# A change to a kernel

A Trainium2 kernel in raw Bass. Each change is traced through the code before it is run; then its result is given, and at the end why.

## The inputs

From the reference program:

~~~python
D_MODEL = 1024
BATCH = 1
SEQ = 512
DEPTH = 4
CTX_LEN = 256
GRID_W = 64
N_MIXERS = 3
EPS = 1e-6
GDN_HEAD_DIM = 128
GDN_QK_HEADS = D_MODEL // GDN_HEAD_DIM
GDN_V_HEADS = 2 * GDN_QK_HEADS
GDN_KEY_DIM = GDN_QK_HEADS * GDN_HEAD_DIM
GDN_VAL_DIM = GDN_V_HEADS * GDN_HEAD_DIM
GDN_CONV_DIM = 2 * GDN_KEY_DIM + GDN_VAL_DIM
GDN_IN_DIM = GDN_CONV_DIM + GDN_VAL_DIM + 4 * GDN_V_HEADS
GDN_CONV_WIDTH = 4
GDN_CHUNK = 64
LRU_WIDTH = D_MODEL
LRU_BLOCKS = 8
LRU_BLOCK = LRU_WIDTH // LRU_BLOCKS
LRU_CONV_WIDTH = 4
LRU_C = 8.0
ATT_HEAD_DIM = 64
ATT_Q_HEADS = D_MODEL // ATT_HEAD_DIM
ATT_KV_HEADS = ATT_Q_HEADS // 4
ATT_GROUP = ATT_Q_HEADS // ATT_KV_HEADS
ATT_Q_DIM = ATT_Q_HEADS * ATT_HEAD_DIM
ATT_KV_DIM = ATT_KV_HEADS * ATT_HEAD_DIM
ATT_IN_DIM = 2 * ATT_Q_DIM + 2 * ATT_KV_DIM
ATT_WINDOW = 128
ATT_BLOCK = 128
ROPE_BASE = 10000.0
N_GDN_LAYERS = (DEPTH + 2) // 3
N_LRU_LAYERS = (DEPTH + 1) // 3
N_ATT_LAYERS = DEPTH // 3
~~~

The reference program's inputs, by name, type and shape:

~~~text
x: float32 [1, 512, 1024]
c: float32 [1, 1024]
ctx: float32 [1, 256, 1024]
c_ctx: float32 [1024]
ada_w: float32 [4, 1024, 3072]
ada_b: float32 [4, 3072]
norm_pre: float32 [4, 1024]
norm_post: float32 [4, 1024]
gdn_w_in: float32 [2, 1024, 6208]
gdn_conv_w: float32 [2, 4, 4096]
gdn_a_log: float32 [2, 2, 16]
gdn_dt_bias: float32 [2, 2, 16]
gdn_g_norm: float32 [2, 128]
gdn_w_out: float32 [2, 2048, 1024]
lru_w_in: float32 [1, 1024, 2048]
lru_conv_w: float32 [1, 4, 1024]
lru_conv_b: float32 [1, 1024]
lru_w_ra: float32 [1, 2, 8, 128, 128]
lru_b_ra: float32 [1, 2, 1024]
lru_w_ri: float32 [1, 2, 8, 128, 128]
lru_b_ri: float32 [1, 2, 1024]
lru_lam: float32 [1, 2, 1024]
lru_w_out: float32 [1, 1024, 1024]
att_w_in: float32 [1, 1024, 2560]
att_sinks: float32 [1, 16]
att_w_out: float32 [1, 1024, 1024]
~~~

## The kernel

This version passes the check below. Parts that the changes do not touch are left out, as marked.

~~~python
from contextlib import ExitStack
import numpy as np
import concourse.bass as bass
from concourse import mybir
F32 = mybir.dt.float32
U32 = mybir.dt.uint32
BF16 = mybir.dt.bfloat16
ACT = mybir.ActivationFunctionType
ALU = mybir.AluOpType
AX = mybir.AxisListType
ds = bass.ds
D = 1024
# ... lines 13 to 16 left out
NT = T // P
# ... lines 18 to 20 left out
PARTS = ((0, CTX), (CTX, T))
GH = 8
# ... lines 23 to 25 left out
AKV, AGRP, AHD, WIN = 4, 4, 64, 128
# ... lines 27 to 67 left out
        self.sem, self.base = entry
        self.per, self.step, self.n = per, step, 0
        entry[1] += loops * per * step
    def at(self, h, k=None):
        k = self.per if k is None else k
        return h * (self.per * self.step) + (self.base + k * self.step)
# ... lines 74 to 83 left out
def build(nc, a):
    ctx = ExitStack()
    with ctx:
# ... lines 87 to 106 left out
        env.ps = ctx.enter_context(nc.psum_tensor("ps", [P, 8, 512], F32))
# ... lines 108 to 117 left out
        for l in range(LAYERS_RUN):
# ... lines 119 to 121 left out
            elif l % 3 == 1:
# ... lines 123 to 152 left out
def carve(env, specs):
    o, out = 0, {}
    for name, shape, *count in specs:
        n = int(np.prod(shape))
        views = []
        for _ in range(count[0] if count else 1):
# ... lines 159 to 161 left out
            elif len(shape) == 3:
# ... lines 163 to 172 left out
def start_phase(env):
# ... lines 174 to 218 left out
    def scalar(act):
# ... lines 220 to 223 left out
        act.copy(env.stat[:, 0, 0:16], c).then_inc(act_s.sem, 1)
# ... lines 225 to 236 left out
def ada_phase(env):
# ... lines 238 to 272 left out
    def scalar(act):
        with act.Fori(0, DEPTH) as h:
            for c in range(NCH):
                act.wait_ge(used.sem, used.at(h, c + 1))
                act.wait_ge(summed.sem, summed.at(h, c + 1 - 2))
                act.copy(v.part[:, c % 2], env.ps[:, c % 2, :]).then_inc(kept.sem, 1)
# ... lines 279 to 305 left out
def norm_phase(env, l):
# ... lines 307 to 340 left out
    def tensor(pe):
        pe.wait_ge(dv.sem, dv.at(0))
        for k in range(KD):
            for s, (t0, t1) in enumerate(((0, CT), (CT, NT))):
                if k >= 2:
                    pe.wait_ge((ev_c, ev_l)[s].sem, (ev_c, ev_l)[s].at(0, k - 1))
                for t in range(t0, t1):
# ... lines 348 to 351 left out
def project(pe, env, slot, banks):
    for b, (t0, t1) in zip(banks, PARTS):
        for k in range(KD):
            mm = pe.matmul(env.ps[:, b, 0:t1 - t0], env.W[:, slot, k, :], env.hT[:, k, t0:t1],
                           start=(k == 0), stop=(k == KD - 1))
    return mm
def ones_sum(pe, env, src, banks):
    for b, (t0, t1) in zip(banks, PARTS):
        mm = pe.matmul(env.ps[:, b, 0:t1 - t0], env.ones, src[:, t0:t1], start=True, stop=True)
    return mm
PADW = T + 6
PAD_AT = (2, 4 + CTX)
CONVW = T + 2
def conv(dve, acc, pad, w, sig, h):
    dve.tensor_scalar(acc[:, 0:CONVW], pad[:, 0:CONVW], w(0), None, ALU.mult).then_inc(sig.sem, 1)
    dve.wait_ge(sig.sem, sig.next(h))
    for j in range(1, 4):
        dve.scalar_tensor_tensor(acc[:, 0:CONVW], pad[:, j:j + CONVW], w(j), acc[:, 0:CONVW],
                                 ALU.mult, ALU.add).then_inc(sig.sem, 1)
        dve.wait_ge(sig.sem, sig.next(h))
class Seq:
    def __init__(self, env, name, keys, step=1, inner=None):
        if name not in env.counted:
            sem = env.ctx.enter_context(env.nc.semaphore(name))
            env.counted[name] = [sem, step]
            env.raised.append((sem, step))
        entry = env.counted[name]
        self.name, self.keys = name, list(keys)
        self.sem, self.base, self.step, self.n = entry[0], entry[1], step, 0
        self.place = {key: i for i, key in enumerate(self.keys)}
        self.units = {key[0] for key in self.keys} if inner is None else set(inner)
        entry[1] += step * len(self.keys)
    def at(self, *key):
        if key not in self.place:
            assert key[0] not in self.units, (self.name, key)
            return self.base
        return self.base + self.step * (self.place[key] + 1)
    def up(self, *key):
        assert self.keys[self.n] == key, (self.name, self.keys[self.n], key)
# ... lines 391 to 398 stand in the diff
BESIDE_E = {8: (0, 2, 4, 6, 8), 16: (0, 1, 2, 3, 8)}
COST = {"E": (0.5, 0.15, 0.15, 0.15), "0": (1,) * 8, "1": (2,) * 8, "G": (0.52,) * 3, "t": (0.26,) * 3, "k": (0.26,) * 3}
def fill_plan(last):
    plan, done, uses, before, last_in = {}, {}, [], {}, {}
    for n in range(-2, GU + 1):
        unit, tile = 0 <= n + 1 < GU, n < 2 * GH - 2
        fresh = unit and n >= 0
        short = last and n % 2 == 1
        steps, bank = [], 6
        def add(use, b, lo=0, hi=None):
            cost = COST[use[0]] if use[0] in COST else COST[use[1]] if use[0] in "XVZ" else ((1,), (2,))[int(use[1])]
            hi = len(cost) if hi is None else hi
            if lo == 0:
                before[n, use] = (b, last_in.get(b))
                last_in[b] = (n, use)
            first = max(CT, lo) if use == "G0" and short else lo
            steps.extend((use, i, len(cost), cost[i]) for i in range(first, hi))
        order = (["X1"] if short else ["X0", "X1"]) * tile
        wide = ["V0", "V1"] * fresh + ["Z0"] * (fresh and not last)
        order += (["o1"] if last else ["o0", "o1"]) * (0 <= n - 1 < GU)
        if unit:
            beside = order.pop(0) if tile else wide.pop(0)
            parts = BESIDE_E[8 if beside[1] == "0" else 16]
            for i in range(4):
                add(f"E{i}", bank)
                add(beside, 13 - bank, parts[i], parts[i + 1])
        order += wide
        if n == -2:
            order = ["X0", "X1", "V0", "V1"] + ["Z0"] * (not last) + ["Z1", "x0", "x1"]
        for use in order:
            add(use, bank)
            bank = 13 - bank
        normed = (["x1"] if short else ["x0", "x1"]) * (tile and n > -2)
        at = 0
        for use in normed:
            if fresh and last:
                add("Z1", bank, at, at + 3 - len(normed))
# ... lines 436 to 440 left out
        small = ["G0", "G1"] * tile + ["k0", "k1"] * (tile and n % 2) + ["t0", "t1"] * unit
        for i, use in enumerate(small):
# ... lines 443 to 449 left out
        evenly = sum(step[3] for step in steps if step[0][0] != "t") - sum(FILL[:2])
        share = max(evenly / sum(FILL[2:]), 0.5) + 0.001
        spent, goal, at = 0.0, 0.0, 0
        for p in range(POS):
            goal += 99 if p == POS - 1 else FILL[p] if p < 2 else FILL[p] * share
            here = []
            least = (lambda use: FIRST[use]) if n == -2 else (lambda use: AFTER.get(use[0], 0))
# ... lines 457 to 465 left out
def gdn_phase(env, l, j):
# ... lines 467 to 471 left out
    v = carve(env, [("pad", (2, PADW)), ("acc", (2, CONVW)), ("q", (T,)), ("k", (T,)), ("kS", (T,)), ("sq", (T,)),
                    ("vtok", (NT, P)), ("ktok", (NT, P)), ("sz", (2, T)), ("KK", (NT, P)), ("QK", (NT, P)),
                    ("OT", (2, T)), ("S", (2, P)), ("R", (2, P)), ("V", (2, P)), ("VK", (2, P)), ("offneg", (P,)),
                    ("NAT", (NT, P), 2), ("MF", (NT, P), 2), ("MT", (NT, P), 2), ("QKD", (NT, P), 4),
                    ("Xb", (NT, P), 2), ("NATb", (NT, P), 2), ("Mb", (NT, P), 2), ("MTb", (NT, P), 2), ("NLOb", (NT, P), 2), ("nidb", (P,)),
                    ("ELb", (T,)), ("ERb", (T,)), ("capb", (2, P)), ("table", (3 * NT * 2, 16))])
    XLb, NLLb = ([flat(t).bitcast(BF16)[:, i * T:(i + 1) * T].rearrange("p (c n) -> p c n", c=NT) for t in v.MF] for i in range(2))
    NAT, MF, MT, Xb, NATb, Mb, MTb = v.NAT, v.MF, v.MT, v.Xb, v.NATb, v.Mb, v.MTb
    QKD = [[v.QKD[2 * u + d] for d in range(2)] for u in range(2)]
    qdw = env.W[:, 3:6].rearrange("p a b c -> p (a b c)").rearrange("p (i c n) -> p i c n", i=4, c=NT)
    QD = [[qdw[:, 2 * u + d] for d in range(2)] for u in range(2)]
    plan, done, uses, before = fill_plan(last)
    U = range(GU)
    SLOTS = range(-2, GU + 1)
    TILES = range(-2, 2 * GH - 2)
    BOTH = range(2)
    seq = lambda name, keys, step=1: Seq(env, "gdn_" + name, keys, step)
    t_w = seq("t_w", [("w",)], 16)
    t_ld = seq("t_ld", [(k,) for k in ("dt0", "dt1", "al0", "al1")], 16)
    t_set = seq("t_set", [(k,) for k in ("sgn", "neg", "zero", "wpad", "r1", "r0f", "r0b", "pad", "xb0", "xb1", "el", "er", "erm0", "erm1", "off", "nid",
                                         "capf", "capb", "hot0", "hot1")])
    t_pad = seq("t_pad", [("w",)])
    t_mm = seq("t_mm", [(k,) for k in ("rows", "turn", "total")])
    t_dve = seq("t_dve", [(k,) for k in ("z0", "z1", "abs", "pos", "sp", "g", "gcf", "gcb", "lnb", "hi", "r1", "mid", "r2", "low", "tok0", "tok1",
                                         "kd0", "kd1", "kt0", "kt1", "neg")])
    t_act = seq("t_act", [(k,) for k in ("al", "e1", "l1", "eg", "neg0", "neg1", "kdec", "dch0", "dch1")])
    t_row = seq("t_row", [(d, k) for d in BOTH for k in range(7)], 16)
    wx = seq("w_x", [(n,) for n in TILES], 16)
    wv = seq("w_v", [(m,) for m in U], 16)
    wz = seq("w_z", [(m,) for m in U], 16)
    el = seq("el", [(m, i) for m in U for i in range(6)], 16)
    eg = seq("eg", [(m, d) for m in U for d in BOTH], 16)
    st = seq("st", [(m,) for m in U], 16)
    ad = Seq(env, "gdn_fill_done", uses, inner=range(GU - 2))
    aev = Seq(env, "gdn_fill_kept", uses, inner=range(GU - 2))
    natd = seq("nat", [(m, d) for m in U for d in BOTH])
    natb = seq("natb", [(m, d) for m in U for d in BOTH])
    nlo = seq("nlo", [(m, d, k) for m in U for d in BOTH for k in ("rest", "mid", "low")])
    minit = seq("minit", [(m, d, k) for m in U for d in BOTH for k in "mt"])
    inx = seq("inx", [(m, lv, d) for m in U for lv in range(LEVELS) for d in BOTH])
# ... lines 512 to 520 stand in the diff
    convx = seq("convx", [(n, i) for n in TILES for i in range(4)])
    convv = seq("convv", [(m, i) for m in U for i in range(4)])
    sx = seq("silu_x", [(n, i) for n in TILES for i in range(1 if last and n % 2 else 0, 2)])
    sv = seq("silu_v", [(m, i) for m in U for i in range(2)])
    sqx = seq("sqx", [(n,) for n in TILES])
    xrs = seq("x_rs", [(n,) for n in TILES])
    nrm = seq("nrm", [(n,) for n in TILES])
    kkn = seq("kkn", [(h,) for h in range(GH)])
    ksd = seq("ks", [(h,) for h in range(GH)])
    rks = seq("rks", [(m, s, d) for m in U for s in range(1, NT) for d in BOTH])
    rr = seq("rr", [(m, s, d) for m in U for s in range(1, NT) for d in BOTH])
    rv = seq("rv", [(m, s, d) for m in U for s in range(NT) for d in BOTH])
    out_at = lambda s: not last or s >= CT
    rve = seq("rve", [(m, s, d, k) for m in U for s in range(NT) for d in BOTH for k in "kv" if (s < NT - 1 if k == "k" else out_at(s))])
    ro = seq("ro", [(m, s, d) for m in U for s in range(NT) for d in BOTH])
    rue = seq("rue", [(m, s, d, k) for m in U for s in range(NT) for d in BOTH for k in "so" if (s < NT - 1 if k == "s" else out_at(s))])
    osq = seq("osq", [(m,) for m in U])
    ors = seq("o_rs", [(m,) for m in U])
    og = seq("og", [(m, i) for m in U for i in range(2)])
    ZC, KC_, QC, VC = 4096, 1024, 0, 2048
    BW = [1, 0] + list(range(NT - 1, CT - 1, -1))
    def chunk(d, s):
        return s if d == 0 else BW[s]
    first_seen = {}
    for s_ in range(NT):
        for d_ in BOTH:
            first_seen.setdefault(chunk(d_, s_), (s_, d_))
    def half_cols(t, s, par):
        return t.rearrange("p c (b two s) -> p c b two s", two=2, s=s)[:, :, :, par, :]
    def sc_col(kind, c, m, d):
        return v.table[:, (kind * NT + c) * 2 + d, m:m + 1]
    def unit(d, c):
        return env.ps[:, 2 * d + c // 3, (c % 3) * P:(c % 3 + 1) * P]
    def both_banks(d):
        return env.ps[:, 2 * d:2 * d + 2, 0:384]
    def halves(t):
        return t.rearrange("p (i c) n -> p i (c n)", i=2)
# ... lines 558 to 563 left out
    R0, R1, R2, R3, R4, R5 = (flat(t) for t in (MF[0], MF[1], MT[0], MT[1], NAT[0], NAT[1]))
# ... lines 565 to 573 left out
    def sync(sp):
# ... lines 575 to 608 left out
        for n in SLOTS:
# ... lines 610 to 618 left out
            if n + 1 in TILES:
# ... lines 620 to 630 left out
    def tensor(pe):
        ps = env.ps
        pe.wait_ge(t_pad.sem, t_pad.at("w"))
        project(pe, env, 4, (0, 1)).then_inc(*t_mm.up("rows"))
        def table(p):
# ... lines 636 to 646 left out
            if p == POS - 1:
                pe.wait_ge(t_act.sem, t_act.at("dch1"))
                pe.wait_ge(t_dve.sem, t_dve.at("neg"))
        def fill(n, use, i, steps):
            m, part = max(n + 1, 0), int(use[1])
            b, prev = before[n, use]
            t0, t1 = PARTS[part % 2]
# ... lines 654 to 666 left out
            elif use[0] in "XVZ":
# ... lines 668 to 671 left out
                mm = pe.matmul(ps[:, b, 0:t1 - t0], env.W[:, slot, i, :], env.hT[:, i, t0:t1], start=(i == 0), stop=(i == KD - 1))
            elif use[0] in "ox":
# ... lines 674 to 677 left out
                mm = pe.matmul(ps[:, b, 0:t1 - t0], env.ones, v.sq[:, t0:t1], start=True, stop=True)
            else:
                c = 3 * part + i
                o = ps[:, b, cols(i)]
                if use[0] == "G":
# ... lines 683 to 685 left out
                elif use[0] == "k":
# ... lines 687 to 693 left out
        def levels(m, p, sides=BOTH):
            if p == 2:
                for d in BOTH:
                    pe.wait_ge(natb.sem, natb.at(m, d))
                    pe.wait_ge(mtf.sem, mtf.at(m - 1, d))
# ... lines 699 to 705 left out
            elif p < 15 and p % 2:
                lv = (p - 1) // 2
                s = 1 << lv
                for d in BOTH:
                    pe.wait_ge(inm.sem, inm.at(m, lv - 1, d, "t"))
                    mcol = half_cols(Mb[d], s, d)
                    for c in range(NT):
                        mm = pe.matmul(ps[:, 2 * d, c * 64:(c + 1) * 64].rearrange("p (b s) -> p b s", s=s),
                                       NATb[d][:, c], mcol[:, c], start=True, stop=True)
                    mm.then_inc(*inx.up(m, lv, d))
            elif p < 15:
                lv = (p - 2) // 2
                s = 1 << lv
                for d in BOTH:
                    pe.wait_ge(inxe.sem, inxe.at(m, lv, d))
                    xcol = half_cols(Xb[d], s, d)
                    tcol = half_cols(MTb[d], s, 1 - d)
                    for c in range(NT):
                        pe.matmul(ps[:, 2 * d + 1, c * 64:(c + 1) * 64].rearrange("p (b s) -> p b s", s=s),
                                  MTb[d][:, c], xcol[:, c], start=True, stop=True)
                        mm = pe.matmul(ps[:, 2 * d, c * 64:(c + 1) * 64].rearrange("p (b s) -> p b s", s=s),
                                       Xb[d][:, c], tcol[:, c], start=True, stop=True)
                    mm.then_inc(*iny.up(m, lv, d))
            elif p == 15:
                for d in BOTH:
                    pe.wait_ge(inm.sem, inm.at(m, LEVELS - 1, d, "t"))
                    pe.wait_ge(nlo.sem, nlo.at(m, d, "low"))
                    for c in range(NT):
                        for i, part in enumerate((NATb[d][:, c], v.NLOb[d][:, c], NLLb[d][:, c], v.nidb)):
                            pe.matmul(unit(d, c), part, Mb[d][:, c], start=(i == 0), stop=False)
                        mm = pe.matmul(unit(d, c), env.identb[:], env.identb[:], start=False, stop=True)
                    mm.then_inc(*rf.up(m, "r0", d))
            elif p == 16:
                for d in BOTH:
                    pe.wait_ge(xlo.sem, xlo.at(m, d))
                    for c in range(NT):
# ... lines 742 to 753 stand in the diff
                c = chunk(d, s)
                if p % 3 == 0:
                    pe.wait_ge(rue.sem, rue.at(m, s - 1, d, "o" if out_at(s - 1) else "s"))
                    pe.wait_ge(ksd.sem, ksd.at(m // 2))
                    pe.matmul(ps[:, 4 + d, 0:P], v.kS[:, cols(c)], v.S[:, d], start=True, stop=True).then_inc(*rks.up(m, s, d))
                elif p % 3 == 1:
                    if s == 0:
                        pe.wait_ge(mtf.sem, mtf.at(m, d))
                        pe.wait_ge(aev.sem, aev.at(m - 1, "t1"))
                        pe.wait_ge(rue.sem, rue.at(m - 1, NT - 1, d, "o"))
                    else:
                        pe.wait_ge(rr.sem, rr.at(m, s, d))
                    pe.matmul(ps[:, 4 + d, P:2 * P], MT[d][:, c], v.R[:, d] if s else v.vtok[:, c],
                              start=True, stop=True).then_inc(*rv.up(m, s, d))
                else:
                    pe.wait_ge(rve.sem, rve.at(m, s, d, "v" if out_at(s) else "k"))
                    if s < NT - 1:
                        if s == 0:
                            pe.wait_ge(aev.sem, aev.at(m // 2 * 2 - 1, "k1"))
                        mm = pe.matmul(ps[:, 4 + d, 2 * P:3 * P], v.ktok[:, c], v.VK[:, d], start=True, stop=True)
                    if not out_at(s):
                        mm.then_inc(*ro.up(m, s, d))
                        continue
                    pe.wait_ge(qkd.sem, qkd.at(m, d))
                    if s > 0:
                        pe.wait_ge(qdd.sem, qdd.at(m, d))
                        pe.matmul(ps[:, 4 + d, 3 * P:4 * P], v.S[:, d], QD[m % 2][d][:, c], start=True, stop=False)
                    pe.matmul(ps[:, 4 + d, 3 * P:4 * P], v.V[:, d], QKD[m % 2][d][:, c], start=(s == 0),
                              stop=True).then_inc(*ro.up(m, s, d))
        for n in SLOTS:
            for p in range(POS):
                if n == -2:
                    table(p)
                if n + 1 in U and p >= 2:
                    levels(n + 1, p, BOTH if p < POS - 1 else BOTH[:1])
                if n in U and 1 <= p <= 17:
# ... lines 790 to 792 left out
            if n + 1 in U:
                levels(n + 1, POS - 1, BOTH[1:])
    def scalar(act):
        ps = env.ps
# ... lines 797 to 819 left out
        def keep(n, use):
            m, part = max(n + 1, 0), int(use[1])
            b = before[n, use][0]
            t0, t1 = PARTS[part % 2]
            src = ps[:, b, 0:t1 - t0]
            three = ps[:, b, 0:384].rearrange("p (c n) -> p c n", n=P)
            padded = slice(PAD_AT[part % 2], PAD_AT[part % 2] + t1 - t0)
# ... lines 827 to 831 left out
            elif use[0] == "X":
                act.wait_ge(convx.sem, convx.at(n - 1, 3))
                act.copy(v.pad[:, 0, padded], src).then_inc(*aev.up(n, use))
            elif use[0] == "V":
                act.wait_ge(convv.sem, convv.at(m - 1, 3))
                act.wait_ge(ad.sem, ad.at(n - 1, "t1"))
                act.copy(v.pad[:, 1, padded], src).then_inc(*aev.up(n, use))
            elif use[0] == "Z":
                act.wait_ge(og.sem, og.at(m - 2, 1))
                act.activation(v.sz[:, m % 2, t0:t1], src, ACT.Silu).then_inc(*aev.up(n, use))
            elif use[0] == "G":
                if n % 2 == 0:
                    act.wait_ge(natd.sem, natd.at(n + 1, 1))
                else:
                    act.wait_ge(qkd.sem, qkd.at(n, 1))
                c = CT if part == 0 and q_from(n) else 0
                act.copy((v.KK if n % 2 == 0 else v.QK)[:, 3 * part + c:3 * part + 3], three[:, c:3]).then_inc(*aev.up(n, use))
            elif use[0] == "k":
                act.wait_ge(ro.sem, ro.at(n, NT - 2, 1))
                act.copy(v.ktok[:, 3 * part:3 * part + 3], three).then_inc(*aev.up(n, use))
            elif use[0] == "t":
                act.wait_ge(rr.sem, rr.at(n, NT - 1, 1))
                act.copy(v.vtok[:, 3 * part:3 * part + 3], three).then_inc(*aev.up(n, use))
            else:
                if use[0] == "x" and (part == 0 or q_from(n)):
                    hold(env, act)
                    act.preload_act_table_set(LNEXP)
                sc, e = (1.0 / P, 0) if use[0] == "o" else (1.0, 0) if n % 2 == 0 else (float(P), 1)
                act.activation(v.sq[:, t0:t1], src, ACT.Ln, scale=sc, bias=env.epsc[:, e:e + 1]).then_inc(*aev.up(n, use))
                if part == 1:
                    act.wait_ge(aev.sem, aev.at(n, use))
                    done_sig = ors.up(n - 1) if use[0] == "o" else xrs.up(n)
                    lo = LO if use[0] == "o" else q_from(n)
                    act.activation(v.sq[:, lo:T], v.sq[:, lo:T], ACT.Exp, scale=-0.5).then_inc(*done_sig)
        def levels(m, p):
            for d in BOTH:
                if p == 2:
                    act.wait_ge(natd.sem, natd.at(m, d))
                    act.copy(NATb[d], NAT[d]).then_inc(*natb.up(m, d))
                elif p < 15 and p % 2:
                    lv = (p - 1) // 2
                    s = 1 << lv
                    act.wait_ge(inx.sem, inx.at(m, lv, d))
                    act.copy(half_cols(Xb[d], s, d),
                             ps[:, 2 * d, 0:384].rearrange("p (c b s) -> p c b s", c=NT, s=s)).then_inc(*inxe.up(m, lv, d))
                elif p == 15:
                    act.wait_ge(rf.sem, rf.at(m, "r0", d))
                    act.copy(halves(Xb[d]), both_banks(d)).then_inc(*rev.up(m, 0, d))
# ... lines 880 to 885 stand in the diff
                act.wait_ge(rv.sem, rv.at(m, s, d))
                if s < NT - 1:
                    act.activation(v.VK[:, d], ps[:, 4 + d, P:2 * P], ACT.Copy,
                                   scale=sc_col(KDEC, c, m, d)).then_inc(*rve.up(m, s, d, "k"))
                if out_at(s):
                    act.copy(v.V[:, d], ps[:, 4 + d, P:2 * P]).then_inc(*rve.up(m, s, d, "v"))
        def silu_x(n):
            h = (n + 2) // 2
            act.wait_ge(convx.sem, convx.at(n, 3))
            act.wait_ge(ad.sem, ad.at(n - 1, "G1"))
            if n % 2 == 0:
                act.wait_ge(ad.sem, ad.at(n - 1, "k1"))
                act.wait_ge(ksd.sem, ksd.at(h - 1))
            else:
                act.wait_ge(qdd.sem, qdd.at(n, 1))
            for i, (t0, t1) in enumerate(PARTS):
                if t0 < q_from(n):
                    continue
                act.activation((v.k if n % 2 == 0 else v.q)[:, t0:t1], v.acc[:, 0, t0 + 2 * i:t1 + 2 * i],
                               ACT.Silu).then_inc(*sx.up(n, i))
        def silu_v(m):
            act.wait_ge(convv.sem, convv.at(m, 3))
            for i, (t0, t1) in enumerate(PARTS):
                act.activation(v.pad[:, 1, PAD_AT[i]:PAD_AT[i] + t1 - t0], v.acc[:, 1, t0 + 2 * i:t1 + 2 * i],
                               ACT.Silu).then_inc(*sv.up(m, i))
        for n in SLOTS:
            m = n + 1
            for p in range(POS):
                if n == -2:
                    table(p)
                if m in U and p >= 2:
                    levels(m, p)
                if n in U and p % 3 == 1 and p <= 16:
                    values(n, p // 3)
                if p == 9 and n in TILES:
                    silu_x(n)
                if p == 14 and m in U:
# ... lines 923 to 929 stand in the diff
        ps = env.ps
        dve.memset(sgn, 1.0).then_inc(*t_set.up("sgn"))
        dve.wait_ge(t_set.sem, t_set.at("sgn"))
        dve.memset(sgn[64:P], -1.0).then_inc(*t_set.up("neg"))
        dve.memset(env.stat[:, 6, 1:3], 0.0).then_inc(*t_set.up("zero"))
        dve.memset(wpad, 0.0).then_inc(*t_set.up("wpad"))
        dve.wait_ge(t_set.sem, t_set.at("wpad"))
        dve.wait_ge(t_w.sem, t_w.at("w"))
        dve.tensor_copy(wpad.rearrange("p k (g x) -> p k g x", g=4)[:, :, :, 0:16],
                        wraw.rearrange("p k (g x) -> p k g x", g=4)).then_inc(*t_pad.up("w"))
        dve.memset(R3[0:64], 1.0).then_inc(*t_set.up("r1"))
        dve.wait_ge(t_set.sem, t_set.at("r1"))
        dve.memset(R3[0:32].rearrange("p (c n) -> p c n", n=P)[:, :, 0:1], 0.0).then_inc(*t_set.up("r0f"))
        dve.memset(R3[32:64].rearrange("p (c n) -> p c n", n=P)[:, :, P - 1:P], 0.0).then_inc(*t_set.up("r0b"))
        dve.memset(v.pad, 0.0).then_inc(*t_set.up("pad"))
        dve.memset(Xb[0], 0.0).then_inc(*t_set.up("xb0"))
        dve.memset(Xb[1], 0.0).then_inc(*t_set.up("xb1"))
        dve.memset(v.ELb, 1.0).then_inc(*t_set.up("el"))
        dve.memset(v.ERb, 1.0).then_inc(*t_set.up("er"))
        dve.wait_ge(t_set.sem, t_set.at("er"))
        for d in BOTH:
            dve.memset(v.ERb[32 * d:32 * d + 3], -1.0).then_inc(*t_set.up(f"erm{d}"))
        dve.tensor_scalar(v.offneg, env.ident, -1.0, None, ALU.add).then_inc(*t_set.up("off"))
        dve.tensor_scalar(v.nidb, env.ident, -1.0, None, ALU.mult).then_inc(*t_set.up("nid"))
        dve.tensor_copy(v.capb[:, 0], env.cap_f).then_inc(*t_set.up("capf"))
        dve.tensor_copy(v.capb[:, 1], env.cap_b).then_inc(*t_set.up("capb"))
        dve.tensor_copy(hot[:, 0], env.ident[:, P - 1:P].broadcast_to([P, P])).then_inc(*t_set.up("hot0"))
        dve.tensor_copy(hot[:, 1], env.ident[:, 0:1].broadcast_to([P, P])).then_inc(*t_set.up("hot1"))
        dve.wait_ge(t_mm.sem, t_mm.at("rows"))
        dve.wait_ge(t_ld.sem, t_ld.at("al1"))
        for i, (t0, t1) in enumerate(PARTS):
            dve.tensor_scalar(R0[:, t0:t1], ps[:, i, 0:t1 - t0], sgn, dtc, ALU.mult, ALU.add).then_inc(*t_dve.up(f"z{i}"))
        dve.wait_ge(t_dve.sem, t_dve.at("z1"))
        dve.scalar_tensor_tensor(R1, R0, -1.0, R0, ALU.mult, ALU.max).then_inc(*t_dve.up("abs"))
        dve.wait_ge(t_dve.sem, t_dve.at("abs"))
        dve.tensor_scalar(R0, R0, 0.0, None, ALU.max).then_inc(*t_dve.up("pos"))
# ... lines 966 to 999 left out
        dve.tensor_scalar(tab[:, NEG], tab[:, NEG], -1.0, None, ALU.mult).then_inc(*t_dve.up("neg"))
        dve.wait_ge(t_dve.sem, t_dve.at("neg"))
        convt = env.vec[:, 2 + j, :].rearrange("p (w t) -> p w t", w=4)
        def conv(i, tile, sig, key, lo):
            col = lambda w: convt[:, w, tile:tile + 1]
            acc, pad = v.acc[:, i], v.pad[:, i]
            lo = lo + 2 if lo else 0
            dve.tensor_scalar(acc[:, lo:CONVW], pad[:, lo:CONVW], col(0), None, ALU.mult).then_inc(*sig.up(key, 0))
            for w in range(1, 4):
                dve.wait_ge(sig.sem, sig.at(key, w - 1))
                dve.scalar_tensor_tensor(acc[:, lo:CONVW], pad[:, lo + w:w + CONVW], col(w), acc[:, lo:CONVW],
                                         ALU.mult, ALU.add).then_inc(*sig.up(key, w))
        def levels(m, p):
            if p == 1:
                for d in BOTH:
                    dve.wait_ge(kkn.sem, kkn.at(m // 2))
                    dve.wait_ge(aev.sem, aev.at(m - 1, ("E1", "E3")[d]))
                    dve.wait_ge(nlo.sem, nlo.at(m - 1, d, "low"))
                    dve.tensor_tensor(NAT[d], v.KK, QKD[m % 2][d], ALU.mult).then_inc(*natd.up(m, d))
            elif p < 15:
                lv = (p - 2) // 2
                s = 1 << lv
                for d in BOTH:
                    wide = lambda t: t.rearrange("p (b s) -> p b s", s=s).unsqueeze(1).broadcast_to([P, NT, 64 // s, s])
                    bank = lambda b: ps[:, b, 0:384].rearrange("p (c b s) -> p c b s", c=NT, s=s)
                    if lv == 0:
                        dve.wait_ge(minit.sem, minit.at(m, d, "t"))
                        dve.wait_ge(inx.sem, inx.at(m, 0, d))
                        src_m, src_t = bank(2 * d), bank(2 * d + 1)
                    else:
                        dve.wait_ge(iny.sem, iny.at(m, lv, d))
                        src_m, src_t = bank(2 * d + 1), bank(2 * d)
                    hold(env, dve)
                    dve.copy_predicated(half_cols(Mb[d], s, d), wide(env.m4[:, d, lv]), src_m).then_inc(*inm.up(m, lv, d, "m"))
                    hold(env, dve)
                    dve.copy_predicated(half_cols(MTb[d], s, 1 - d), wide(env.m4[:, 1 - d, lv]), src_t).then_inc(*inm.up(m, lv, d, "t"))
            elif p == 16:
# ... lines 1037 to 1047 stand in the diff
                    dve.tensor_tensor(QKD[m % 2][d][:, c:NT], QKD[m % 2][d][:, c:NT], v.QK[:, c:NT], ALU.mult).then_inc(*qkd.up(m, d))
        def scan(m, p):
            s = p // 3
            for d in BOTH:
                c = chunk(d, s)
                if p % 3 == 0:
                    dve.wait_ge(rks.sem, rks.at(m, s, d))
                    dve.scalar_tensor_tensor(v.R[:, d], ps[:, 4 + d, 0:P], sc_col(NEG, c, m, d), v.vtok[:, c],
                                             ALU.mult, ALU.add).then_inc(*rr.up(m, s, d))
                else:
                    dve.wait_ge(ro.sem, ro.at(m, s, d))
                    if s == 0:
                        dve.tensor_copy(v.S[:, d], ps[:, 4 + d, 2 * P:3 * P]).then_inc(*rue.up(m, s, d, "s"))
                    elif s < NT - 1:
                        dve.scalar_tensor_tensor(v.S[:, d], v.S[:, d], sc_col(DCH, c, m, d), ps[:, 4 + d, 2 * P:3 * P],
                                                 ALU.mult, ALU.add).then_inc(*rue.up(m, s, d, "s"))
                    if not out_at(s):
                        continue
                    ot = v.OT[:, m % 2, cols(c)]
                    if s == LO // P and d == 0:
                        dve.wait_ge(st.sem, st.at(m - 2))
                    if first_seen[c] == (s, d):
                        dve.tensor_copy(ot, ps[:, 4 + d, 3 * P:4 * P]).then_inc(*rue.up(m, s, d, "o"))
                    else:
                        dve.tensor_tensor(ot, ot, ps[:, 4 + d, 3 * P:4 * P], ALU.add).then_inc(*rue.up(m, s, d, "o"))
        def finish(m):
            ot = v.OT[:, m % 2, LO:T]
            dve.wait_ge(ors.sem, ors.at(m))
            dve.scalar_tensor_tensor(ot, ot, env.vec[:, 1, GN_ROW + j:GN_ROW + j + 1], v.sq[:, LO:T],
                                     ALU.mult, ALU.mult).then_inc(*og.up(m, 0))
            dve.wait_ge(og.sem, og.at(m, 0))
            dve.wait_ge(aev.sem, aev.at(vz(m - 1), "Z1"))
            dve.tensor_tensor(ot, ot, v.sz[:, m % 2, LO:T], ALU.mult).then_inc(*og.up(m, 1))
        for n in SLOTS:
            m = n + 1
            for p in range(POS):
                if p == 0 and n % 2 and m in U:
                    dve.wait_ge(aev.sem, aev.at(n - 1, "G1"))
                    dve.tensor_tensor(v.KK, v.KK, v.offneg.unsqueeze(1).broadcast_to([P, NT, P]), ALU.mult).then_inc(*kkn.up(m // 2))
                if m in U and (p in (1, 17) or (p >= 2 and p % 2 == 0)):
                    levels(m, p)
                if n in U and 2 <= p <= 17 and p % 3 != 1:
                    scan(n, p)
                if p == 7 and n in TILES:
                    h = (n + 2) // 2
                    dve.wait_ge(aev.sem, aev.at(n, "X1"))
                    dve.wait_ge(sx.sem, sx.at(n - 1, 1))
                    conv(0, h + (8 if n % 2 == 0 else 0), convx, n, q_from(n))
                if p == 9 and n - 1 in U:
                    finish(n - 1)
                if p == 13 and m in U:
# ... lines 1099 to 1105 stand in the diff
                    dve.tensor_tensor(t[:, lo:T], t[:, lo:T], v.sq[:, lo:T], ALU.mult).then_inc(*nrm.up(n))
    def gpsimd(pool):
        pool.wait_ge(t_set.sem, t_set.at("hot1"))
        pool.wait_ge(t_dve.sem, t_dve.at("neg"))
        idb = env.ident.unsqueeze(1).broadcast_to([P, NT, P])
        for n in SLOTS:
# ... lines 1112 to 1120 stand in the diff
                    pool.tensor_tensor(NAT[d], NAT[d], NATb[d], ALU.subtract).then_inc(*nlo.up(m, d, "rest"))
                    pool.wait_ge(nlo.sem, nlo.at(m, d, "rest"))
                    pool.tensor_copy(v.NLOb[d], NAT[d]).then_inc(*nlo.up(m, d, "mid"))
                    pool.wait_ge(nlo.sem, nlo.at(m, d, "mid"))
                    pool.tensor_tensor(NLLb[d], NAT[d], v.NLOb[d], ALU.subtract).then_inc(*nlo.up(m, d, "low"))
            if n in TILES:
                t = v.k if n % 2 == 0 else v.q
                pool.wait_ge(sx.sem, sx.at(n, 1))
                pool.wait_ge(og.sem, og.at(n - 1, 0))
                lo = q_from(n)
                pool.tensor_tensor(v.sq[:, lo:T], t[:, lo:T], t[:, lo:T], ALU.mult).then_inc(*sqx.up(n))
            if m in U:
                pool.wait_ge(nrm.sem, nrm.at(n if n % 2 else n - 1))
                pool.wait_ge(eg.sem, eg.at(m, 1))
                for d in BOTH:
                    qd = flat(QD[m % 2][d])[:, LO:T]
                    pool.tensor_tensor(qd, qd, v.q[:, LO:T], ALU.mult).then_inc(*qdd.up(m, d))
            if n % 2 and m in U:
                pool.wait_ge(rks.sem, rks.at(n, NT - 1, 1))
                pool.wait_ge(nrm.sem, nrm.at(n - 1))
                pool.tensor_copy(v.kS, v.k).then_inc(*ksd.up(m // 2))
            if n in U:
                pool.wait_ge(rue.sem, rue.at(n, NT - 1, 1, "o"))
                pool.wait_ge(nrm.sem, nrm.at(n))
                pool.wait_ge(og.sem, og.at(n - 1, 0))
                ot = v.OT[:, n % 2, LO:T]
                pool.tensor_tensor(v.sq[:, LO:T], ot, ot, ALU.mult).then_inc(*osq.up(n))
    return dict(sync=sync, tensor=tensor, scalar=scalar, vector=vector, gpsimd=gpsimd)
def lru_phase(env, l):
    a = env.a
    j = 0
    v = carve(env, [("pad", (PADW,), 2), ("acc", (CONVW,), 2), ("sg", (T,), 2), ("gt", (T,), 2), ("lam", (7, 16)), ("h0", (T,)), ("h1", (T,)),
                    ("r", (2, T), 2), ("i", (2, T), 2), ("t", (2, T), 2), ("a", (2, T), 2), ("gw", (4, P), 2)])
    N = range(LRU_N)
    seq = lambda name, keys, step=1: Seq(env, "lru_" + name, keys, step)
    per = lambda *inner: [(n,) + k for n in N for k in inner]
# ... lines 1157 to 1179 left out
    def u_part(n, i):
        t0, t1 = PARTS[i]
        return v.acc[n % 2][:, ACC_AT[i]:ACC_AT[i] + t1 - t0]
# ... lines 1183 to 1212 left out
        ps = env.ps
# ... lines 1214 to 1235 left out
    def scalar(act):
        ps = env.ps
# ... lines 1238 to 1242 left out
        def keep_u(n):
            act.wait_ge(ud.sem, ud.at(n))
            act.wait_ge(cv.sem, cv.at(n - 2, 3))
            for i, (t0, t1) in enumerate(PARTS):
                act.copy(v.pad[n % 2][:, PAD_AT[i]:PAD_AT[i] + t1 - t0], ps[:, i, 0:t1 - t0]).then_inc(*pad.up(n, i))
        keep_u(0)
        act.wait_ge(lamd.sem, lamd.at(0))
        for n in N:
            act.wait_ge(zd.sem, zd.at(n))
            act.wait_ge(og.sem, og.at(n - 2, 1))
            for i, (t0, t1) in enumerate(PARTS):
                act.activation(v.sg[n % 2][:, t0:t1], ps[:, 2 + i, 0:t1 - t0], ACT.Silu).then_inc(*sgd.up(n, i))
            for g in range(4):
# ... lines 1256 to 1259 left out
                for i, (t0, t1) in enumerate(PARTS):
                    act.activation((v.r, v.i)[g % 2][n % 2][:, g // 2, t0:t1], ps[:, 4 + 2 * (g % 2) + i, 0:t1 - t0], ACT.Sigmoid,
# ... lines 1262 to 1273 left out
    def vector(dve):
# ... lines 1275 to 1317 left out
        def recur(n):
# ... lines 1319 to 1328 left out
            rev = lambda x, t0, t1: x[:, t0:t1][:, ::-1]
            dve.tensor_tensor_scan(rev(v.h1, 0, CTX), rev(A[:, 1], 0, CTX), rev(B[:, 1], 0, CTX), 0.0,
                                   ALU.mult, ALU.add).then_inc(*scn.up(n, 1))
            dve.wait_ge(scn.sem, scn.at(n, 1))
            dve.tensor_tensor_scan(rev(v.h1, CTX, T), rev(A[:, 1], CTX, T), rev(B[:, 1], CTX, T),
# ... lines 1334 to 1345 left out
    def gpsimd(pool):
        for n in N:
            for d in range(2):
                pool.wait_ge(sig.sem, sig.at(n, 2 * d + 1, 1))
                for i, (t0, t1) in enumerate(PARTS):
                    x = v.i[n % 2][:, d, t0:t1]
# ... lines 1352 to 1363 left out
        spent, goal, at = 0.0, 0.0, 0
# ... lines 1365 to 1377 left out
def att_phase(env, l):
# ... lines 1379 to 1386 left out
    seq = lambda name, keys, step=1: Seq(env, "att_" + name, keys, step)
    G = range(AKV)
    TILES = range(AKV * NT)
# ... lines 1390 to 1392 left out
    before = {}
    for g in G:
        for i, use in enumerate(ATT_USES):
# ... lines 1396 to 1403 left out
    blocks_of = [(n, i) for n in TILES for i in range(len(blocks(n % NT)))]
    skl = seq("sink_ld", [("all",)], 16)
    cst = seq("cst", [(k,) for k in ("band", "dup0", "dup1", "pdup0", "pdup1")])
    wkv = seq("w_kv", [(g, i) for g in G for i in range(2)], 16)
    wq = seq("w_q", [(g, u) for g in G for u in range(2)], 16)
    wz = seq("w_z", [(g, u) for g in G for u in range(2)], 16)
    st = seq("st", [(g,) for g in G], 16)
    ad = seq("fill_done", [(g, use) for g in G for use in ATT_USES])
    aev = seq("fill_act", [(g, use) for g in G for use in ATT_USES if use not in on_dve])
    dev = seq("fill_dve", [(g, use) for g in G for use in ATT_USES if use in on_dve])
    cosd = seq("cos", [(g, u) for g in G for u in range(2)])
    rad = seq("rope", [(g, k) for g in G for k in ("k", 0, 1)])
    szd = seq("silu_z", [(g,) for g in G])
# ... lines 1417 to 1420 left out
    sed = seq("sink_arg", [(n,) for n in TILES])
    esd = seq("sink_exp", [(n,) for n in TILES])
    den = seq("den", [(n, k) for n in TILES for k in ("sum", "rec")])
    nrm = seq("prob", [(n, r) for n in TILES for r in range(AGRP)])
    tp = seq("turn", blocks_of)
    te = seq("turned", blocks_of)
    pv = seq("values", [(n,) for n in TILES])
    og = seq("gated", [(n,) for n in TILES])
# ... lines 1429 to 1446 left out
    def sync(sp):
        wk = a["att_w_in"][j].rearrange("(k p) n -> p k n", p=P)
        def load(g, kind):
# ... lines 1450 to 1452 left out
            for u in range(2):
# ... lines 1454 to 1456 left out
                elif kind == "Z":
# ... lines 1458 to 1462 left out
        for g in G:
# ... lines 1464 to 1475 left out
    def tensor(pe):
        ps = env.ps
        pe.wait_ge(cst.sem, cst.at("pdup1"))
        def fill(g, use, i, end):
# ... lines 1480 to 1484 left out
            if use[0] in "KQZ":
# ... lines 1486 to 1489 left out
                t0, t1 = PARTS[int(use[-1])]
                mm = pe.matmul(ps[:, b, 0:t1 - t0], env.W[:, slot, i, :], env.hT[:, i, t0:t1], start=(i == 0), stop=(i == KD - 1))
            elif use == "vt":
                mm = pe.transpose(ps[:, b, i * AHD:(i + 1) * AHD], v.kv[AHD:P, i * P:(i + 1) * P], env.ident[AHD:P, AHD:P])
            elif use[0] == "k":
# ... lines 1495 to 1561 left out
    def scalar(act):
        ps = env.ps
        def keep(g, use):
            act.wait_ge(ad.sem, ad.at(g, use))
            src = evict_source(use)
            if use[0] == "K":
                act.wait_ge(ad.sem, ad.at(g - 1, "vt"))
                act.copy(v.kv[:, lanes(use)], src).then_inc(*aev.up(g, use))
            elif use[0] == "Q":
                act.wait_ge(sc.sem, sc.at(ATT_STEP * (g - 1) - 1, 1))
                act.activation(v.q[g % 2][:, int(use[1]), lanes(use)], src, ACT.Copy, scale=SC).then_inc(*aev.up(g, use))
            elif use == "kd0":
                act.wait_ge(sc.sem, sc.at(ATT_STEP * (g - 1) - 1, 1))
                act.copy(v.k[g % 2][:, 0:CTX], src).then_inc(*aev.up(g, use))
            elif use == "vt":
                act.wait_ge(pv.sem, pv.at(NT * (g - 1) - 1))
                act.copy(v.vt[g % 2], ps[:, fill_bank(use), 0:NT * AHD].rearrange("p (t e) -> p t e", t=NT)).then_inc(*aev.up(g, use))
            else:
                act.wait_ge(og.sem, og.at(NT * (g - 1) - 1))
                act.copy(v.sz[g % 2][:, int(use[1]), lanes(use)], src).then_inc(*aev.up(g, use))
# ... lines 1582 to 1596 left out
        for p in SLOTS:
            if p in PAIRS:
                exps(p)
            for third in range(3):
# ... lines 1601 to 1603 left out
                for n, i in turns_at(p, third):
                    act.wait_ge(tp.sem, tp.at(n, i))
                    act.wait_ge(pv.sem, pv.at(n - 2))
                    act.copy(v.pt[n % 2][:, i], ps[:, 4, :]).then_inc(*te.up(n, i))
# ... lines 1608 to 1612 left out
        ps = env.ps
# ... lines 1614 to 1675 left out
    def gpsimd(pool):
        for g in G:
# ... lines 1678 to 1691 left out
def out_phase(env, l):
# ... lines 1693 to 1706 left out
    seq = lambda name, keys, step=1: Seq(env, "out_" + name, keys, step)
# ... lines 1708 to 1743 left out
        ps = env.ps
# ... lines 1745 to 1781 left out
    def scalar(act):
        ps = env.ps
        for n in range(4):
            act.wait_ge(gbm.sem, gbm.at(n))
            act.copy(gb[:, n // 2, (n % 2) * 512:(n % 2 + 1) * 512], ps[:, 4 + n, :]).then_inc(*gbe.up(n))
        drawn = [ysq.base, xsq.base]
        for stage, n in order:
# ... lines 1789 to 1799 left out
            elif stage == "X":
# ... lines 1801 to 1813 left out
    def vector(dve):
        ps = env.ps
# ... lines 1816 to 1822 left out
        for stage, n in order:
# ... lines 1824 to 1841 left out
            elif stage == "X":
# ... lines 1843 to 1876 left out
~~~

## The check

Each version is built for the chip and then run in the instruction-level simulator with its race detector on. The run must end, and the outputs must be finite and agree with the reference within bounds. A version can fail by a data race, a semaphore race, a deadlock, NaN or inf, wrong values, a read of memory that it has not written, or a refusal by the build. The simulator fills memory that was never written with NaN and refuses most reads of bytes that still belong to an earlier tile. The race detector takes semaphore waits and drains, with what follows from them, as order. Queue order serves between TensorE's matmuls and transposes, except in the row-tile case below; on another engine it does not order a compute instruction's write after an earlier compute instruction's read, whatever the distance. It also counts as data races, when nothing orders them, two engines on one PSUM bank and 32-partition quadrant, reads included; two matmuls from different row tiles of one tiling mode into one bank and quadrant; and two Pool instructions in which different Q7 cores both read or both write the same 16 partitions, the cores being counted from each operand's start partition. A wait on an engine's compute instruction covers its earlier compute instructions. Most reads of SBUF or PSUM bytes last written under another tensor's name are refused, padding included.

## Change 1, to the kernel above

~~~diff
--- before.py
+++ after.py
@@ -391,8 +391,8 @@
         self.n += 1
         return self.sem, self.step
 GU = 2 * GH
-POS = 18
-FILL = (9, 9, 4, 5, 5, 4, 5, 5, 3, 5, 5, 4, 5, 5, 4, 5, 6)
+POS = 19
+FILL = (9, 9, 4, 5, 5, 4, 5, 5, 3, 5, 5, 4, 5, 5, 4, 3, 5, 5)
 AFTER = {"x": 12, "G": 15, "k": 15, "t": POS - 1}
 FIRST = {"X0": 0, "X1": 1, "V0": 2, "V1": 4, "Z0": 6, "Z1": 8, "x0": 12, "x1": 12, "G0": 16, "G1": 16}
 SPLIT = {2: (8,), 4: (5, 6, 8), 6: (4, 5, 6, 7, 8)}
@@ -512,9 +512,10 @@
     inxe = seq("inxe", [(m, lv, d) for m in U for lv in range(1, LEVELS) for d in BOTH])
     iny = seq("iny", [(m, lv, d) for m in U for lv in range(1, LEVELS) for d in BOTH])
     inm = seq("inm", [(m, lv, d, k) for m in U for lv in range(LEVELS) for d in BOTH for k in "mt"])
-    rf = seq("rf", [(m, k, d) for m in U for k in ("r0", "t1", "t2") for d in BOTH])
-    rev = seq("rev", [(m, i, d) for m in U for i in range(2) for d in BOTH])
+    rf = seq("rf", [(m, k, d) for m in U for k in ("r0", "t1", "t2", "t3") for d in BOTH])
+    rev = seq("rev", [(m, i, d) for m in U for i in range(3) for d in BOTH])
     xlo = seq("xlo", [(m, d) for m in U for d in BOTH])
+    m1 = seq("m1", [(m, d) for m in U for d in BOTH])
     mtf = seq("mtf", [(m, d) for m in U for d in BOTH])
     qkd = seq("qkd", [(m, d) for m in U for d in BOTH])
     qdd = seq("qdd", [(m, d) for m in U for d in BOTH])
@@ -742,12 +743,19 @@
                         pe.matmul(unit(d, c), Xb[d][:, c], MTb[d][:, c], start=True, stop=False)
                         mm = pe.matmul(unit(d, c), XLb[d][:, c], MTb[d][:, c], start=False, stop=True)
                     mm.then_inc(*rf.up(m, "t1", d))
-            else:
-                for d in sides:
+            elif p == 17:
+                for d in BOTH:
                     pe.wait_ge(rev.sem, rev.at(m, 1, d))
+                    pe.wait_ge(m1.sem, m1.at(m, d))
                     for c in range(NT):
                         mm = pe.matmul(unit(d, c), Xb[d][:, c], Mb[d][:, c], start=False, stop=True, skip_group_check=True)
                     mm.then_inc(*rf.up(m, "t2", d))
+            else:
+                for d in sides:
+                    pe.wait_ge(rev.sem, rev.at(m, 2, d))
+                    for c in range(NT):
+                        mm = pe.matmul(unit(d, c), Xb[d][:, c], MTb[d][:, c], start=True, stop=True)
+                    mm.then_inc(*rf.up(m, "t3", d))
         def scan(m, p):
             s = p // 3 if p != 1 else 0
             for d in BOTH:
@@ -880,6 +888,9 @@
                 elif p == 16:
                     act.wait_ge(rf.sem, rf.at(m, "t1", d))
                     act.copy(halves(Mb[d]), both_banks(d)).then_inc(*rev.up(m, 1, d))
+                elif p == 17:
+                    act.wait_ge(rf.sem, rf.at(m, "t2", d))
+                    act.copy(halves(MTb[d]), both_banks(d)).then_inc(*rev.up(m, 2, d))
         def values(m, s):
             for d in BOTH:
                 c = chunk(d, s)
@@ -923,7 +934,7 @@
                     silu_v(m)
                 for use in done[n, p]:
                     keep(n, use)
-                if p == 16 and m in U:
+                if p == 17 and m in U:
                     hold(env, act)
                     act.preload_act_table_set(LNEXP)
     def vector(dve):
@@ -1037,11 +1048,15 @@
                 for d in BOTH:
                     dve.wait_ge(rev.sem, rev.at(m, 0, d))
                     dve.tensor_tensor(halves(XLb[d]), both_banks(d), halves(Xb[d]), ALU.subtract).then_inc(*xlo.up(m, d))
+            elif p == 17:
+                for d in BOTH:
+                    dve.wait_ge(rev.sem, rev.at(m, 1, d))
+                    dve.wait_ge(rv.sem, rv.at(m - 1, NT - 1, d))
+                    dve.tensor_tensor(halves(MT[d]), halves(MTb[d]), both_banks(d), ALU.add).then_inc(*m1.up(m, d))
             else:
                 for d in BOTH:
-                    dve.wait_ge(rf.sem, rf.at(m, "t2", d))
-                    dve.wait_ge(rv.sem, rv.at(m - 1, NT - 1, d))
-                    dve.tensor_tensor(halves(MT[d]), halves(MTb[d]), both_banks(d), ALU.add).then_inc(*mtf.up(m, d))
+                    dve.wait_ge(rf.sem, rf.at(m, "t3", d))
+                    dve.tensor_tensor(halves(MT[d]), halves(MT[d]), both_banks(d), ALU.add).then_inc(*mtf.up(m, d))
                 for d in BOTH:
                     dve.wait_ge(aev.sem, aev.at(m - 1 if m % 2 == 0 else m - 2, "G1"))
                     c = LO // P
@@ -1099,7 +1114,7 @@
                     dve.wait_ge(aev.sem, aev.at(vz(n), "V1"))
                     dve.wait_ge(sv.sem, sv.at(m - 1, 1))
                     conv(1, 16 + m, convv, m, 0)
-                if p == 15 and n in TILES:
+                if p == 14 and n in TILES:
                     t = v.k if n % 2 == 0 else v.q
                     dve.wait_ge(xrs.sem, xrs.at(n))
                     lo = q_from(n)
@@ -1112,9 +1127,8 @@
             m = n + 1
             if m in U:
                 for d in BOTH:
-                    pool.wait_ge(rf.sem, rf.at(m - 1, "t2", d))
+                    pool.wait_ge(rf.sem, rf.at(m - 1, "t3", d))
                     pool.tensor_copy(Mb[d], idb).then_inc(*minit.up(m, d, "m"))
-                    pool.wait_ge(mtf.sem, mtf.at(m - 1, d))
                     pool.tensor_copy(MTb[d], idb).then_inc(*minit.up(m, d, "t"))
                 for d in BOTH:
                     pool.wait_ge(natb.sem, natb.at(m, d))
~~~

### Trace

1. Hunks in order.
   - `POS` goes 18→19. `FILL` gets a new shape.
   - `rf` gains key "t3". `rev` gains index 2. `m1` is a new semaphore.
   - PE `levels`: p==17 does t2 after waits on `rev` 1 and `m1`. The `else` (p=18) does t3 on banks 2d and 2d+1 from Xb and MTb.
   - ACT: p==17 copies the banks into MTb.
   - ACT: the LNEXP preload moves from 16 to 17.
   - DVE: p==17 writes MT = MTb + banks. The `else` does MT += banks and signals `mtf`.
   - DVE: the k/q normalisation moves from 15 to 14.
   - Pool: waits on t3 instead of t2 and drops the wait on `mtf`.

2. Loop reach. The PE calls `levels` for p≥2, with `BOTH[:1]` at p=POS-1=18 and `BOTH[1:]` after the slot. The `else` branch, now p=18 only, uses `sides`; p=17 uses `BOTH`. The rf order is r0 0, r0 1, t1 0, t1 1, t2 0, t2 1, t3 0, t3 1, which matches the keys (m,k,d). DVE calls `levels` for p in (1,17) or even p≥2, so 16, 17 and 18 each run once. ACT calls it at 17, and at 18 no branch matches. The scans stop at 17 and `values` at 16, so s never reaches 6.

3. `FILL` length. The new tuple has 18 entries, and index p is read only for p<POS-1=18. In bounds.

4. First half of the chain for m=0, d=0, in slot n=-1. t1 lands in banks 0 and 1. ACT p16 waits rf t1, copies to Mb and raises rev 1. DVE p17: `dve.wait_ge(rev.sem, rev.at(m, 1, d))`, so its read of banks 0 and 1 follows ACT's read; no two-engine conflict. It writes MT[0] after `rv.at(m - 1, NT - 1, d)`, the last PE read of MT by the previous unit (base for m=0). Then m1 rises. PE p17 waits rev 1 and m1 before writing the banks, so both readers are done.

5. Second half. ACT p17 waits t2, then overwrites MTb. Could DVE's m1 still be reading MTb? t2 was issued behind `pe.wait_ge(m1.sem, m1.at(m, d))`, so the t2 wait carries it. The t1 matmuls that read MTb precede t2 on the PE. PE p18 waits rev 2 and writes the banks after ACT's read. DVE p18 waits t3, then reads the banks and MT. The MT read-after-write on DVE needs a semaphore path: m1→PE→t2→ACT→t3→DVE. It exists, and the in-place add has equal patterns.

6. Next unit. PE level 2 waits `mtf.at(m - 1, d)` before touching banks 2d and 2d+1, so DVE's last bank read is ordered. Scan s=0 waits `mtf.at(m, d)` before reading MT, after both MT writes. Xb is next written by ACT at p=3 after `inx(m,1,d)`, a PE instruction later than t3.

7. Pool without the mtf wait. `pool.wait_ge(rf.sem, rf.at(m - 1, "t3", d))` covers t2's read of Mb, t3's read of MTb, ACT's writes of both, and DVE's m1 read of MTb through step 5. The final DVE add now reads MT, not MTb, so nothing is left for mtf to protect there. NLOb's and NLLb's readers (r0 matmuls) lie earlier on the PE too. Closed by the t3 wait.

8. Arithmetic. Call the residual map R and the bf16 transposed inverse B. t1 = RB and Mb = RB. t2 adds R·RB with `start=False`, giving RB+R²B, copied to MTb. t3 = R²B+R³B. MT = B+RB, then plus t3: B+RB+R²B+R³B, one Neumann term more than before.
   Is the t2 accumulation sound? By the PSUM page of the Trainium skill, a first matmul clears the written bits of its whole bank on the quadrants. So t1's start for c=1 and c=2 clears the bits of c=0; after t1 only c=2 and c=5 have bits, and t2 overwrites the other chunks. There the old result was B+R²B. The new one takes B+RB before t2 and then adds R·R²B, giving B+RB+R³B. The lost term shrinks from RB to R²B. Either way the new value is no worse for small R.

9. Deadlock around 16–18. DVE p17 needs ACT p16 and PE scan p16 (rv s=5), both before PE level 17. PE level 17 needs DVE p17, whose earlier DVE work (scan 15, xlo at 16) needs only PE work up to 15. ACT p17 needs t2; PE p18 needs ACT p17's `levels`, which comes before its keeps. DVE scan 17 needs `ro` from PE scan 17, after PE level 17, which needs only the DVE levels before it. DVE p18's wait for "G1" of the current slot depends on PE fills and ACT keeps, none of which wait on DVE p18. No cycle.

10. Normalisation at 14. DVE stops on `xrs.at(n)`, after its level 14 and scan 14 (s=4). PE can then go through level 15 (needs inm of level 14) and scan 15 (needs rue s=4), and sticks at level 16, on xlo. So x1 must be filled by p=15.
    For a full middle slot, costs are about E 3.8, X and V 48, Z 24, o and x 6, G 3.1. The share is near 67/72=0.93. The goals are 64.5 after p=12, 69.1 after 13, 72.8 after 14, 75.7 after 15. X, V, Z0, E, o and x come to 65.8, plus whatever Z1 pieces precede x1; those lines are partly left out, but the last-layer form puts three k steps there at most (6). That gives about 71.8, inside p=14.
    Last layer, even n: share near 0.81, x1 ends near 62.8, goal after 14 is 65.6. Odd n ends near 52, at p=12. n=-1 has share 0.5 and x runs at 12.

11. n=-2. `FIRST` puts x1 at p=12, ahead of the normalisation at 14. Here m=-1 is not in U: no levels, scans or V conv follow on DVE that the PE needs, and the DVE table work precedes the loop. The stop is harmless. PE `table(POS-1)` follows the constant; ACT's table lines are left out.

12. Coverage lost by an earlier nrm. Pool's uses of `nrm` protect k, q and sq; sq's writes also wait `og`, and kS waits `rks` itself. The printed waits need no scan-15 coverage from nrm; sync's are left out.

13. Preload at 17. It only names the table set; the copies before and after it are fillers of every set. The new copy is ordered by its own wait.

14. Operands. DVE has one PSUM input per op and writes to SBUF; the ACT copy is PSUM→SBUF; t3 is bf16×bf16 into one bank per unit. m1 adds one semaphore and no memory.

15. Weighing. No fault was found. The riskiest new access is ACT's overwrite of MTb while DVE's m1 might read it; `pe.wait_ge(m1.sem, m1.at(m, d))` ahead of t2 closes it. The residual risks are in the omitted plan and sync lines. The forecast is that the version passes.

Verdict before the run: it passes the check (chance of passing: 87 in 100).

### Result

The version passed the check. It also gave the right result on a Trainium2 chip.

## Why change 1 passed

A near version failed with a data race:

~~~text
PsumBankConflict: PSUM bank conflict (core 0): DVE READ(ps) and the earlier Activation READ(ps) both use PSUM bank 0, partitions 0-31, and nothing orders them: the earlier instruction is Activation instruction #93 and engine DVE is only synchronized with Activation instructions through #92.
Prior Instruction I-23627 : ACT TensorCopy wait:S[gdn_rf]>=4 out=[dt.bfloat16@arena_set+45360:[[60704, 128], [1, 768]]] in=[dt.float32@ps_set:[[4096, 128], [512, 2], [1, 384]]]  update:S[gdn_rev]++1
[cut]
~~~

From that version to this one:

~~~diff
--- before.py
+++ after.py
@@ -394,5 +394,5 @@
 POS = 19
 FILL = (9, 9, 4, 5, 5, 4, 5, 5, 3, 5, 5, 4, 5, 5, 4, 3, 5, 5)
-AFTER = {"x": 12, "G": 16, "k": 16, "t": POS - 1}
+AFTER = {"x": 12, "G": 15, "k": 15, "t": POS - 1}
 FIRST = {"X0": 0, "X1": 1, "V0": 2, "V1": 4, "Z0": 6, "Z1": 8, "x0": 12, "x1": 12, "G0": 16, "G1": 16}
 SPLIT = {2: (8,), 4: (5, 6, 8), 6: (4, 5, 6, 7, 8)}
@@ -1051,5 +1051,5 @@
             elif p == 17:
                 for d in BOTH:
-                    dve.wait_ge(rf.sem, rf.at(m, "t1", d))
+                    dve.wait_ge(rev.sem, rev.at(m, 1, d))
                     dve.wait_ge(rv.sem, rv.at(m - 1, NT - 1, d))
                     dve.tensor_tensor(halves(MT[d]), halves(MTb[d]), both_banks(d), ALU.add).then_inc(*m1.up(m, d))
@@ -1115,5 +1115,5 @@
                     dve.wait_ge(sv.sem, sv.at(m - 1, 1))
                     conv(1, 16 + m, convv, m, 0)
-                if p == 15 and n in TILES:
+                if p == 14 and n in TILES:
                     t = v.k if n % 2 == 0 else v.q
                     dve.wait_ge(xrs.sem, xrs.at(n))
~~~

The tightest place is PSUM banks `2 * d` and `2 * d + 1` after the "t1" matmuls, because two engines now read them. ACT copies them to `Mb[d]` in `levels` at p 16, and DVE adds them to `MTb[d]` at p 17. `dve.wait_ge(rev.sem, rev.at(m, 1, d))` puts DVE behind ACT's copy.

The near version waited there on `rf.at(m, "t1", d)`, the same value that releases ACT. The message names this pair: an ACT copy of [512, 2] by [1, 384] with `wait:S[gdn_rf]>=4` and update `gdn_rev`, against a DVE read of bank 0. `Seq` starts at base 1, so 4 is "t1" for m = 0, d = 0, which matches bank 0.

The rule is that two engines on one bank and quadrant need an order, reads included. The check's text states it, the message reports it, and the PSUM page confirms it for hardware, where colliding reads mostly return wrong data. The near version on a chip: not run.

Later uses are chained: "t2" waits for `rev` 1 and `m1`, ACT's copy into MTb waits for "t2", "t3" waits for `rev` 2, and the last add waits for "t3". The other two hunks of the near diff do not order this pair.

The trace in hindsight. Step 4 decided it: it quotes the wait that separates the two reads of the banks. Step 15 ranks the MTb overwrite as the riskiest access, but the near run broke on the bank pair of step 4.

Step 10 is false in "three k steps there at most (6)": the slice `at, at + 3 - len(normed)` gives two steps, cost 4, for one or two `normed` entries. For even n in the last layer x1 therefore ends near 60.8, not "62.8". The conclusion stands.

Steps 10 and 11 rest partly on left-out plan lines, and 12 on left-out sync lines. The pass settles the doubts about deadlock from the normalisation at 14, and the values under step 8's written-bit reading; the chip run gave right results too.

To carry over. When a change makes a second engine read a PSUM bank that another engine already reads after the same matmul, check that its wait is on the first reader's signal, not only on the matmul's, since two reads of one bank and quadrant also conflict.
